# A change to a kernel

A Trainium2 kernel in raw Bass. Each change is traced through the code before it is run; then its result is given, and at the end why.

## The inputs

From the reference program:

~~~python
D_MODEL = 1024
BATCH = 1
SEQ = 512
DEPTH = 1
HEAD_DIM = 64
MIX_WIDTH = D_MODEL
DIFF_VDIM = 2 * HEAD_DIM
DIFF_HEADS = (MIX_WIDTH // 2) // DIFF_VDIM
SB_HEADS = (MIX_WIDTH // 2) // HEAD_DIM
DIFF_QK = DIFF_HEADS * 2 * HEAD_DIM
DIFF_V = DIFF_HEADS * DIFF_VDIM
SB_W = SB_HEADS * HEAD_DIM
IN_COLS = 2 * DIFF_QK + DIFF_V + 3 * SB_W
Q_BLOCK = 128
N_GROUPS = 4
EXPERTS_PER_GROUP = 8
TOP_K_IN_GROUP = 2
D_EXPERT = 256
N_MOD = 6
EPS = 1e-6
kernel_name = "hymba_diff_stickbreak_hmoe_block"
_drawn_inputs = setup_inputs
def setup_inputs(seed: int = 0) -> dict:
    key = jax.random.key(seed)
    ks = jax.random.split(key, 24)
    f32 = jnp.float32
    L, D, d = DEPTH, D_MODEL, HEAD_DIM
    G, E, F = N_GROUPS, EXPERTS_PER_GROUP, D_EXPERT
    nrm = lambda k, shape, s: jax.random.normal(k, shape, f32) * s
    return {
        "x": nrm(ks[0], (BATCH, SEQ, D), 1.0),
        "c": nrm(ks[1], (BATCH, D), 1.0),
        "w_ada": nrm(ks[2], (L, D, N_MOD * D), 0.5 * D ** -0.5),
        "b_ada": nrm(ks[3], (L, N_MOD * D), 0.02),
        "g_attn": 1.0 + nrm(ks[4], (L, D), 0.05),
        "w_in": nrm(ks[5], (L, D, IN_COLS), D ** -0.5),
        "q_norm_g": 1.0 + nrm(ks[6], (L, d), 0.05),
        "k_norm_g": 1.0 + nrm(ks[7], (L, d), 0.05),
        "lambda_q1": nrm(ks[8], (L, d), 0.1),
        "lambda_k1": nrm(ks[9], (L, d), 0.1),
        "lambda_q2": nrm(ks[10], (L, d), 0.1),
        "lambda_k2": nrm(ks[11], (L, d), 0.1),
        "diff_out_g": 1.0 + nrm(ks[12], (L, DIFF_VDIM), 0.05),
        "sb_out_g": 1.0 + nrm(ks[13], (L, d), 0.05),
        "w_out": nrm(ks[14], (L, MIX_WIDTH, D), MIX_WIDTH ** -0.5),
        "g_ffn": 1.0 + nrm(ks[15], (L, D), 0.05),
        "w_group": nrm(ks[16], (L, D, G), D ** -0.5),
        "b_group": nrm(ks[17], (L, G), 0.01),
        "w_erouter": nrm(ks[18], (L, G, D, E), D ** -0.5),
        "b_expert": nrm(ks[19], (L, G, E), 0.01),
        "w1": nrm(ks[20], (L, G, E, D, F), D ** -0.5),
        "w3": nrm(ks[21], (L, G, E, D, F), D ** -0.5),
        "w2": nrm(ks[22], (L, G, E, F, D), F ** -0.5),
    }
def setup_inputs(seed=0):
    import zlib
    import numpy as np
    out = dict(_drawn_inputs(seed))
    spreads = {}
    factors = {'g_attn': 3.439,
     'q_norm_g': 6.832,
     'k_norm_g': 7.317,
     'lambda_q1': 4.368,
     'lambda_k1': 8.0,
     'lambda_q2': 8.0,
     'diff_out_g': 5.338,
     'sb_out_g': 4.548,
     'g_ffn': 3.164,
     'b_group': 8.0,
     'b_expert': 8.0}
    for name, (base, spread) in spreads.items():
        noise = np.random.default_rng([zlib.crc32(name.encode()), seed]).standard_normal(out[name].shape)
        drawn = base * np.exp(spread * noise) if base else spread * noise
        out[name] = __import__('jax').numpy.asarray(drawn.astype(out[name].dtype))
    for name, factor in factors.items():
        out[name] = (out[name] * factor).astype(out[name].dtype)
    return out
~~~

## The kernel

This version passes the check below. Parts that the changes do not touch are left out, as marked.

~~~python
from contextlib import ExitStack
import concourse.bass as bass
from concourse import mybir
F32 = mybir.dt.float32
F32R = mybir.dt.float32r
BF16 = mybir.dt.bfloat16
F16 = mybir.dt.float16
I32 = mybir.dt.int32
ALU = mybir.AluOpType
ACT = mybir.ActivationFunctionType
X = mybir.AxisListType.X
P = 128
T = 512
D = 1024
NT = T // P
KD = D // P
# ... lines 17 to 19 left out
G = 4
EG = 8
# ... lines 22 to 28 stand in the diff
NQOV = (MAXOV + 1) // 2
NCOL = NQ + NQOV
R = 3
SKIP = 60000
# ... lines 33 to 77 left out
def hymba_block(nc, x, c, w_ada, b_ada, g_attn, w_in, q_norm_g, k_norm_g, lambda_q1, lambda_k1,
# ... lines 79 to 85 left out
    y_dram = nc.dram_tensor("pair_rows", (2 * T, D), F32, kind="Internal").ap()
    with ExitStack() as ctx:
        def sb(name, shape, dt=F32):
            return ctx.enter_context(nc.sbuf_tensor(name, shape, dt))
# ... lines 90 to 95 left out
        def sem(name):
            return ctx.enter_context(nc.semaphore(name))
# ... lines 98 to 102 left out
        mixT = sb("mixT", [P, KD, T])
        gates = sb("gates", [P, 2, D])
        alibi = sb("alibi", [P, DH, T])
# ... lines 106 to 119 stand in the diff
        w_hi = rounded("w_hi", [P, KD, 512], "work", 4096)
        w_hi_spare = rounded("w_hi_spare", [P, KD, P], "work", 3072)
# ... lines 122 to 139 left out
        x2T = work[:, 2048:4096].rearrange("p (r k) -> p r k", r=2)
        onehot = work[:, 2048:2560].bitcast(F16).rearrange("p (c s) -> p c s", c=2 * NT)
        pair_table = work[:, 2560:2560 + 2 * NCOL]
        rows = work[:, 4096:6144].rearrange("p (r k) -> p r k", r=2)
# ... lines 144 to 149 stand in the diff
        spread = rt[:, 256:256 + T].rearrange("p (t s) -> p t s", t=NT)
        collect = rt[:, 256 + T:256 + 2 * T].rearrange("p (t k) -> p t k", t=NT)
        place_w = rt[:, 1424:1432]
# ... lines 153 to 171 left out
        masks = rt[:, 1200:1392].bitcast(BF16).rearrange("p (k t e) -> p k t e", k=3, t=NT)
# ... lines 173 to 177 left out
        at = [0]
        def cols(n):
            at[0] += n
            return small[:, at[0] - n:at[0]]
# ... lines 182 to 184 left out
        mod = cols(32).rearrange("p (v k) -> p v k", v=4)
        gqk, out_g = cols(2), cols(2)
        eps = cols(1)
        ssx, rx, ss2, r2 = cols(4), cols(4), cols(4), cols(4)
        lam, neglam = cols(4), cols(1)
        mx, nmx, lsum, rl = (cols(4).rearrange("p (r m) -> p r m", r=2) for _ in range(4))
        sso, ro = cols(16).rearrange("p (r k) -> p r k", r=2), cols(16).rearrange("p (r k) -> p r k", r=2)
# ... lines 192 to 201 stand in the diff
        c_in, params_in, gate_bias_in = sem("c_in"), sem("params_in"), sem("gate_bias_in")
        wr_ready, x_again, early_in = sem("wr_ready"), sem("x_again"), sem("early_in")
# ... lines 204 to 227 left out
        pair_sq, pair_sums, pair_rstd, pair_mix = (sem(n) for n in ("pair_sq", "pair_sums", "pair_rstd", "pair_mix"))
# ... lines 229 to 235 stand in the diff
        plan_ready = sem("plan_ready")
# ... lines 237 to 251 left out
        eps_ready, consts_dve, lam_exp = sem("eps_ready"), sem("consts_dve"), sem("lam_exp")
# ... lines 253 to 271 left out
        scale_w = [stage[:, 2, :].rearrange("p (k n) -> p k n", k=4),
# ... lines 273 to 286 stand in the diff
                           w_erouter[:, g].rearrange("l (p k) e -> (l p) (k e)", k=KD)))
# ... lines 288 to 315 left out
        def _(sp):
# ... lines 317 to 328 left out
            for n in range(8):
# ... lines 330 to 341 left out
                src = in_v[:, :, n * 512:(n + 1) * 512] if n < 6 else out_v[:, 4 * (n - 6):4 * (n - 6) + 4, :]
# ... lines 343 to 388 left out
            sp.wait_ge(y_stored[1], 16 * (NQ // 2 - 1))
            sp.wait_ge(y_stored[0], nq * 16 + 16 * (NQ // 2))
            for t in range(NT):
                dst, src = fin_pair(t), y_dram.rearrange("(k t p) n -> t p k n", k=2, p=P)[t]
                if t < NT - 1:
                    sp.dma_start(dst, src).then_inc(pairs_in[t], 16)
                else:
                    sp.dma_start(dst[:, :, 0:512], src[:, :, 0:512]).then_inc(pairs_in[t], 16)
                    sp.dma_start(dst[:, :, 512:1024], src[:, :, 512:1024]).then_inc(pairs_tail, 16)
# ... lines 398 to 404 left out
        def _(pool):
            chain = [0]
            def link(ins):
                chain[0] += 1
                ins.then_inc(pool_chain, 1)
                pool.wait_ge(pool_chain, chain[0])
            g = nc.gpsimd
            link(g.memset(consts[:, 0, :], 1.0))
            g.affine_select(out=ident, in_=ident, pattern=[[-1, P]], compare_op=ALU.is_equal, fill=0.0,
                            base=0, channel_multiplier=1).then_inc(consts_ready, 1)
            link(g.memset(negtri[:].bitcast(F32), -1.0))
            g.affine_select(out=negtri[:], in_=negtri[:].bitcast(F32), pattern=[[-1, P]], compare_op=ALU.is_ge, fill=0.0,
                            base=0, channel_multiplier=1).then_inc(consts_ready, 1)
            g.memset(negones[:].bitcast(F32), -1.0).then_inc(consts_ready, 1)
            link(g.memset(ident_bf, 1.0))
            g.affine_select(out=ident_bf, in_=ident_bf, pattern=[[-1, P]], compare_op=ALU.is_equal, fill=0.0,
                            base=0, channel_multiplier=1).then_inc(consts_ready, 1)
            link(g.memset(later_bf, -1e30))
            g.affine_select(out=later_bf, in_=later_bf, pattern=[[-1, P]], compare_op=ALU.is_ge, fill=0.0,
                            base=0, channel_multiplier=1).then_inc(consts_ready, 1)
            link(g.memset(tri_bf[:], 1.0))
            g.affine_select(out=tri_bf[:], in_=tri_bf[:], pattern=[[1, P]], compare_op=ALU.is_gt, fill=0.0,
                            base=0, channel_multiplier=-1).then_inc(consts_ready, 1)
            link(g.iota(ramp, pattern=[[-1, T]], base=3 * P, channel_multiplier=1))
            for h in range(DH):
                slope = 2.0 ** (-8.0 * (h + 1) / DH)
# ... lines 431 to 436 stand in the diff
            g.tensor_copy(b_iota, ints[:, 32:32 + 2 * NQOV]).then_inc(memset_ready, 1)
            link(g.iota(ints[:, 72:80], pattern=[[-1, 8]], base=8, channel_multiplier=0))
            g.tensor_copy(rev, ints[:, 72:80]).then_inc(memset_ready, 1)
            link(g.iota(ints[:, 48:56], pattern=[[T, 2], [P, NT]], base=1, channel_multiplier=1))
            g.tensor_copy(pair_id, ints[:, 48:56]).then_inc(memset_ready, 1)
            for v in range(GATE_A, GATE_F + 1):
                for i in range(4):
# ... lines 444 to 447 left out
                    if n == 2:
                        for k in range(6, KD):
                            pool.wait_ge(hT_hi_ready, KD)
                            g.tensor_tensor(hT_lo[:, k, :], hT[:, k, :], hT_hi[:, k, :].bitcast(F32),
                                            ALU.subtract).then_inc(hT_lo_pool, 1)
                        pool.wait_ge(shift_used, 4)
# ... lines 454 to 461 stand in the diff
                for u, vec in enumerate((GATE_A, GATE_F)):
# ... lines 463 to 465 left out
            for w in range(2 * NT - 1):
                pool.wait_ge(y_scaled, w + 1)
                xh = xr[:, w // 2, (w % 2) * 512:(w % 2) * 512 + 512]
# ... lines 469 to 474 stand in the diff
            pool.wait_ge(rows_zero, 1)
# ... lines 476 to 487 left out
            for q in range(NQ):
                if q + 3 < NQ:
                    pool.wait_ge(eT_done, q + 2)
# ... lines 491 to 496 stand in the diff
            pool.wait_ge(plan_ready, 1)
            nq = pool.value_load(plan[0:1, 2 * NQOV:2 * NQOV + 1], min_val=0, max_val=NQOV)
            for m in range(NQOV):
                with pool.If(nq > m):
                    pool.wait_ge(y_stored[0], 16 * (NQ // 2 + m))
                    gather(NQ + m, 0)
                    pool.wait_ge(ysb_ready, NQ + m)
                    scatter(NQ + m, 0)
        @block.scalar
        def _(act):
            chain = [0]
            def link(ins):
                chain[0] += 1
                ins.then_inc(act_chain, 1)
                act.wait_ge(act_chain, chain[0])
# ... lines 512 to 519 left out
            for t in range(NT):
# ... lines 521 to 524 left out
                a.activation(xn[:, t, :], xr[:, t, :], ACT.Copy, scale=rx[:, t:t + 1]).then_inc(xn_ready, 1)
            def w_round(n):
# ... lines 527 to 532 left out
                a.activation(hi, raw, ACT.Copy).then_inc(w_hi_ready, 1)
# ... lines 534 to 543 left out
            def qk_evac(n):
# ... lines 545 to 547 left out
                src = banks[:, job_no[("qk", n)] % 2, :]
# ... lines 549 to 556 left out
            def job_evac(job):
                n = job_no[job]
                src = banks[:, n % 2, :]
# ... lines 560 to 638 left out
            for s in range(STEPS):
# ... lines 640 to 659 left out
                for f in range(DH):
                    if s == fin_step(f):
                        out_rstd(f)
# ... lines 663 to 668 stand in the diff
                link(a.activation(r2[:, t:t + 1], ss2[:, t:t + 1], ACT.Ln, bias=eps, scale=1.0 / D))
                link(a.activation(r2[:, t:t + 1], r2[:, t:t + 1], ACT.Exp, scale=-0.5))
                if t >= 2:
                    act.wait_ge(xn_stored, 16 * t)
                a.activation(xnb[:, t % 2, :].rearrange("p (k j) -> p k j", k=KD),
                             xr[:, t, :].rearrange("p (j k) -> p k j", k=KD), ACT.Copy,
                             scale=r2[:, t:t + 1]).then_inc(xnb_ready, 1)
                act.wait_ge(xnb_ready, t + 1)
                act.dma_start(xn_dram[t * P:(t + 1) * P, :], xnb[:, t % 2, :]).then_inc(xn_stored, 16)
            act.wait_ge(g_exp_in, 1)
            a.activation(exp_g, exp_g, ACT.Exp).then_inc(g_exp, 1)
            act.wait_ge(d_in, 1)
# ... lines 681 to 687 left out
            def gate_pair(n):
# ... lines 689 to 691 left out
                a.activation(geT, banks[:, 3, 0:FC * P], ACT.Copy).then_inc(geT_ready, 1)
# ... lines 693 to 700 left out
            for t in range(1, NT - 1):
                act.wait_ge(pairs_in[t], 16)
                a.activation(fin_pair(t)[:, 1, :], fin_pair(t)[:, 1, :], ACT.Copy,
                             scale=wpair[:, 1, t:t + 1]).then_inc(fin_a, 1)
            t = NT - 1
            for half, arrived in enumerate((pairs_in[t], pairs_tail)):
                act.wait_ge(arrived, 16)
                second = fin_pair(t)[:, 1, half * 512:half * 512 + 512]
                a.activation(second, second, ACT.Copy, scale=wpair[:, 1, t:t + 1]).then_inc(fin_a, 1)
        @block.vector
        def _(dve):
            chain = [0]
            def link(ins):
                chain[0] += 1
                ins.then_inc(dve_chain, 1)
                dve.wait_ge(dve_chain, chain[0])
# ... lines 717 to 735 left out
                    dve.wait_ge(used, k + 1)
# ... lines 737 to 743 stand in the diff
            dve.wait_ge(silu_c, 1)
            first_sums(0, shift_w, shift_used)
            first_sums(1, scale_w, scale_used)
            def ada_quarter(vec, i):
# ... lines 748 to 753 left out
                n, src, arrived, value = quarter(vec, i)
                dve.wait_ge(arrived, value)
                link(accumulate(acc[:, vec % 2, :], src[:, 0, :], 2 * i, i == 0))
                if i == 3 and vec in (SHIFT_F, SCALE_F):
                    last_by_col(by_col[:, vec - SHIFT_F, :], acc[:, vec % 2, :], src[:, 1, :]).then_inc(ada_used, 1)
                else:
                    accumulate(acc[:, vec % 2, :], src[:, 1, :], 2 * i + 1, False).then_inc(ada_used, 1)
                dve.wait_ge(ada_used, n + 1)
            def w_rest(n):
                raw, hi, lo, _, _ = split_chunk(n)
                dve.wait_ge(w_hi_ready, n + 1)
                v.tensor_tensor(lo, raw, hi.bitcast(F32), ALU.subtract).then_inc(w_split, 1)
# ... lines 766 to 777 left out
            for k in range(6):
                dve.wait_ge(hT_hi_ready, k + 1)
                v.tensor_tensor(hT_lo[:, k, :], hT[:, k, :], hT_hi[:, k, :].bitcast(F32),
                                ALU.subtract).then_inc(hT_lo_dve, 1)
# ... lines 782 to 806 left out
            def job_evac(job):
                n = job_no[job]
                src = banks[:, n % 2, :]
                if job[0] == "gate":
# ... lines 811 to 813 left out
                    v.tensor_tensor(dst, src, dst, ALU.add).then_inc(bank_free[n % 2], 1)
                elif job[0] == "col":
                    dve.wait_ge(job_done, n + 1)
                    w = job[1]
                    v.tensor_tensor(mod[:, w, :], src[:, 0:8], b_col[:, w, :], ALU.add).then_inc(bank_free[n % 2], 1)
                    dve.wait_ge(bank_free[n % 2], freed[job][1])
# ... lines 820 to 831 stand in the diff
                job_evac(job)
# ... lines 833 to 920 left out
            def copy_x2T(t):
                dve.wait_ge(fT_done, t + 1)
                if t >= 2:
                    dve.wait_ge(logits_done, t - 1)
                v.tensor_copy(x2T[:, t % 2, :], banks[:, 6:8, :].rearrange("p b k -> p (b k)")).then_inc(x2T_ready, 1)
            for w in range(2 * NT):
# ... lines 927 to 933 left out
                if w >= 4 and w < 2 * NT - 1:
                    copy_x2T(w - 4)
            dve.wait_ge(y_scaled, 2 * NT)
# ... lines 937 to 1045 stand in the diff
            link(v.tensor_scalar(plan[0:1, 0:2 * NQOV], nover, float(E - 1), None, ALU.min))
            last = plan[0:1, 2 * NQOV:2 * NQOV + 1]
            link(v.tensor_scalar(last, incl[0:1, E - 1:E], 1.0, None, ALU.add))
            v.tensor_scalar(last, last, 1, None, ALU.logical_shift_right).then_inc(plan_ready, 1)
# ... lines 1050 to 1057 left out
            def modulate(n, r):
                dve.wait_ge(eT_done, n)
                dst = heT[:, r, :].rearrange("p (k t) -> p k t", k=KD)
                src = banks[:, 0:2, :].rearrange("p b (k t) -> p (b k) t", t=P)
                v.tensor_tensor(dst, src, mod[:, 3, :].unsqueeze(2).to_broadcast([P, KD, P]), ALU.mult).then_inc(he_mul, 1)
                dve.wait_ge(he_mul, n)
                v.tensor_tensor(dst, dst, mod[:, 2, :].unsqueeze(2).to_broadcast([P, KD, P]), ALU.add).then_inc(heT_ready, 1)
# ... lines 1065 to 1072 left out
            def modulate_first():
# ... lines 1074 to 1076 left out
                src = banks[:, 0, :].rearrange("p (k t) -> p k t", t=P)
                v.tensor_tensor(dst, src, mod[:, 3, 0:half].unsqueeze(2).to_broadcast([P, half, P]), ALU.mult).then_inc(he_mul, 1)
                dve.wait_ge(he_mul, 1)
                v.tensor_tensor(dst, dst, mod[:, 2, 0:half].unsqueeze(2).to_broadcast([P, half, P]), ALU.add).then_inc(heT_ready, 1)
# ... lines 1081 to 1087 stand in the diff
            link(ins)
            for t in range(NT):
                ins = v.scalar_tensor_tensor(out=spread[:, t, :], in0=onehot[:, NT + t, :], scalar=place_w[:, NT + t:NT + t + 1],
# ... lines 1091 to 1110 left out
            with dve.If(nq > 0):
                with dve.Fori(0, nq) as m:
                    modulate(m + (NQ + 1), 0)
                    gated(m + NQ)
                    dve.wait_ge(y_stored[0], m * 16 + 16 * (NQ // 2))
                    y_evac(m + NQ, 0)
            gated(nq + NQ)
            dve.wait_ge(y_stored[1], 16 * (NQ // 2 - 1))
# ... lines 1119 to 1144 left out
        @block.tensor
# ... lines 1146 to 1152 stand in the diff
            def column_sums(v, used):
# ... lines 1154 to 1175 left out
            def run(job, part=None):
                ks = range(KD) if part is None else range(part * KD // 2, (part + 1) * KD // 2)
                n = job_no[job]
                bank = banks[:, n % 2, :]
# ... lines 1180 to 1188 left out
                elif kind == "col":
                    v = job[1] + 1
                    pe.wait_ge(ada_used, 4 * (v - 1))
                    for k in range(KD):
                        ins = mm(bank[:, k:k + 1], by_col[:, v - SHIFT_F, k * P:(k + 1) * P],
                                 ones[:, 0:1], start=(k == 0), stop=True, skip_group_check=True)
                elif kind == "shift_router":
# ... lines 1196 to 1202 stand in the diff
                pe.wait_ge(sq_ready, n + 1)
                if n >= 2:
                    pe.wait_ge(rqk_ready, n - 1)
                mm(banks[:, 2 + n % 2, :], halves, sqb[:, n % 2, :], start=True, stop=True).then_inc(norm_done, 1)
# ... lines 1207 to 1399 left out
            def rows_T(t):
                pe.wait_ge(x2_ready, 2 * t + 2)
                if t >= 1:
                    pe.wait_ge(x2T_ready, t)
                for k in range(KD):
                    ins = nc.tensor.transpose(banks[:, 6 + k // 4, (k % 4) * P:(k % 4 + 1) * P],
                                              xr[:, t, :].rearrange("p (j k) -> p k j", k=KD)[:, k, :], ident)
# ... lines 1407 to 1418 stand in the diff
            out_proj(3, range(7))
# ... lines 1420 to 1430 left out
            pe.wait_ge(masks_ready, 1)
            for t in range(NT):
                for j in range(t + 1):
                    mm(banks[:, 0, t * E:(t + 1) * E], tri_bf[:] if j == t else ones_bf[:], masks[:, 2, j, :],
                       start=(t == 0), stop=(j == t), skip_group_check=True)
            for j in range(NT):
# ... lines 1437 to 1444 stand in the diff
            def expert_T(n, arrived, r):
# ... lines 1446 to 1570 left out
~~~

## The check

Each version is built for the chip and then run in the instruction-level simulator with its race detector on. The run must end, and the outputs must be finite and agree with the reference within bounds. A version can fail by a data race, a semaphore race, a deadlock, NaN or inf, wrong values, a read of memory that it has not written, or a refusal by the build. The simulator fills memory that was never written with NaN and refuses most reads of bytes that still belong to an earlier tile. The race detector takes semaphore waits and drains, with what follows from them, as order. Queue order serves between TensorE's matmuls and transposes, except in the row-tile case below; on another engine it does not order a compute instruction's write after an earlier compute instruction's read, whatever the distance. It also counts as data races, when nothing orders them, two engines on one PSUM bank and 32-partition quadrant, reads included; two matmuls from different row tiles of one tiling mode into one bank and quadrant; and two Pool instructions in which different Q7 cores both read or both write the same 16 partitions, the cores being counted from each operand's start partition. A wait on an engine's compute instruction covers its earlier compute instructions. Most reads of SBUF or PSUM bytes last written under another tensor's name are refused, padding included.

## Change 1, to the kernel above

~~~diff
--- before.py
+++ after.py
@@ -22,7 +22,8 @@
 E = G * EG
 F = 256
 FC = F // P
-NR = G + G * EG
+GP = EG
+NR = GP + G * EG
 C = 64
 MAXOV = 2 * T // (C + 1)
 NQ = E // 2
@@ -106,14 +107,14 @@
         work = placed_sb("work", [P, 8192])
         obuf = sb("obuf", [P, 4, T])
         consts = placed_sb("consts", [P, 6, P])
-        wr = sb("wr", [P, KD, NR])
+        wr = sb("wr", [P, KD, G + E])
         wrA = sb("wrA", [P, KD, NR])
-        small = sb("small", [P, 296])
+        small = sb("small", [P, 264])
         router_row = sb("router_row", [1, 2, NR])
         tri_bf = sb("tri_bf", [P, P], BF16)
         ones_bf = sb("ones_bf", [P, P], BF16)
         tables = sb("tables", [P, 2, NCOL], I32)
-        ints = sb("ints", [P, 96], I32)
+        ints = sb("ints", [P, 80], I32)
         plan = sb("plan", [1, 2 * NQOV + 2], I32)
         hT_hi = rounded("hT_hi", [P, KD, T], "xr")
         hT_lo = rounded("hT_lo", [P, KD, T], "hT")
@@ -144,6 +145,7 @@
         heT = work[:, 0:2048].rearrange("p (r k) -> p r k", r=2)
         ysb = work[:, 2048:4096].rearrange("p (r k) -> p r k", r=2)
         slot_iota, slot_int = work[:, 6144:6144 + P], work[:, 6400:6400 + P].bitcast(I32)
+        over_base, zero32, col_base = work[:, 6272:6304], work[:, 6304:6336], work[:, 6336:6336 + NCOL]
         gact, ge_act = work[:, 6144:6144 + F], work[:, 6144 + F:6144 + 2 * F]
         rt = work[:, 6656:8192]
         geT = rt[:, 0:FC * P]
@@ -192,10 +194,9 @@
         wpair = cols(8).rearrange("p (k t) -> p k t", k=2)
         rev = cols(8)
         e64 = cols(32)
-        zero32 = cols(32)
         pair_id = cols(8)
         b_iota = cols(2 * NQOV)
-        assert at[0] <= 296
+        assert at[0] <= 264
         banks = ctx.enter_context(nc.psum_tensor("banks", [P, 8, 512], F32))
         zps = [banks[:, 3 * r:3 * r + 3, :].rearrange("p b k -> p (b k)") for r in range(2)]
         x_in = [sem(f"x_in{t}") for t in range(NT)]
@@ -229,7 +230,7 @@
         y_done, y_scaled, x2_ready = sem("y_done"), sem("y_scaled"), sem("x2_ready")
         xnb_ready, xn_stored, fT_done, x2T_ready, logits_done = (sem(n) for n in (
             "xnb_ready", "xn_stored", "fT_done", "x2T_ready", "logits_done"))
-        wrA_ready = sem("wrA_ready")
+        wrA_ready, x2T_act, scatter_ready = sem("wrA_ready"), sem("x2T_act"), sem("scatter_ready")
         g_exp_in, g_exp, d_in, d_exp = sem("g_exp_in"), sem("g_exp"), sem("d_in"), sem("d_exp")
         masks_ready, rank_done, onehot_ready, table_done, table_ready = (sem(n) for n in (
             "masks_ready", "rank_done", "onehot_ready", "table_done", "table_ready"))
@@ -273,14 +274,14 @@
                    stage[:, 1, :].rearrange("p (k n) -> p k n", k=4)]
         def row(v):
             return v.rearrange("l n -> (l n)").partition_broadcast(P)
-        wr_raw = wrA[:].rearrange("p k r -> p (k r)")
+        wr_raw = wrA[:].rearrange("p k r -> p (k r)")[:, 0:KD * (G + E)]
         params = [
             (b_col[:, 2:4, :], b_cols_v[:, SHIFT_F:SCALE_F + 1, :]),
             (g_col[:, 1, :], g_ffn.rearrange("l (p k) -> (l p) k", k=KD)),
             (out_g[:, 0:1], diff_out_g.rearrange("l (p o) -> (l p) o", o=1)),
             (wr_raw[:, 0:KD * G], w_group.rearrange("l (p k) g -> (l p) (k g)", k=KD)),
             (router_row[0:1, 0, 0:G], b_group),
-            (router_row[0:1, 0, G:NR], b_expert.rearrange("l g e -> l (g e)")),
+            (router_row[0:1, 0, GP:NR], b_expert.rearrange("l g e -> l (g e)")),
         ]
         for g in range(G):
             params.append((wr_raw[:, KD * (G + g * EG):KD * (G + (g + 1) * EG)],
@@ -431,6 +432,7 @@
                 link(g.tensor_scalar(alibi[:, h, :], ramp, -slope, None, ALU.mult))
                 g.affine_select(out=alibi[:, h, :], in_=alibi[:, h, :], pattern=[[-1, T]], compare_op=ALU.is_ge,
                                 fill=-1e30, base=3 * P, channel_multiplier=1).then_inc(alibi_ready, 1)
+            g.memset(router_row[0:1, 1, G:GP], -1e30).then_inc(memset_ready, 1)
             link(g.iota(ints[:, 0:32], pattern=[[C, E]], base=0, channel_multiplier=0))
             g.tensor_copy(e64, ints[:, 0:32]).then_inc(memset_ready, 1)
             link(g.iota(ints[:, 32:32 + 2 * NQOV], pattern=[[1, 2 * NQOV]], base=0, channel_multiplier=0))
@@ -454,8 +456,10 @@
                         g.memset(nought, 0.0).then_inc(zero_ready, 1)
                         pool.wait_ge(params_in, 16 * N_PARAMS)
                         g.tensor_copy(wr[:, :, 0:G], wr_raw[:, 0:KD * G].rearrange("p (k g) -> p k g", g=G))
-                        g.tensor_copy(wr[:, :, G:NR].rearrange("p k (g e) -> p g k e", g=G),
+                        g.tensor_copy(wr[:, :, G:G + E].rearrange("p k (g e) -> p g k e", g=G),
                                       wr_raw[:, KD * G:].rearrange("p (g k e) -> p g k e", g=G, k=KD)).then_inc(wr_ready, 1)
+                        pool.wait_ge(wr_ready, 1)
+                        g.memset(wrA[:, :, G:GP], 0.0).then_inc(wr_ready, 1)
                     if n >= 2:
                         pool.wait_ge(ada_used, n - 1)
                     g.dma_start(dst, ada_v[:, 2 * i:2 * i + 2, v * D:(v + 1) * D]).then_inc(arrived, 16)
@@ -469,6 +473,8 @@
                 g.tensor_tensor(xh, xh, obuf[:, w % 2, :], ALU.add).then_inc(x2_ready, 1)
             link(g.iota(slot_int, pattern=[[1, P]], base=0, channel_multiplier=0))
             g.tensor_copy(slot_iota, slot_int).then_inc(memset_ready, 1)
+            link(g.iota(ints[:, 0:NCOL], pattern=[[P, NCOL]], base=0, channel_multiplier=0))
+            g.tensor_copy(col_base, ints[:, 0:NCOL]).then_inc(memset_ready, 1)
             g.memset(rows, 0.0).then_inc(rows_zero, 1)
             pool.wait_ge(table_ready, 1)
             pool.wait_ge(xn_stored, 16 * NT)
@@ -491,6 +497,7 @@
                     gather(q + 3, (q + 3) % 2)
                 if q == 0:
                     pool.wait_ge(zero_stored, 16)
+                    pool.wait_ge(scatter_ready, 1)
                 if q < NQ - 1:
                     pool.wait_ge(ysb_ready, q + 1)
                     scatter(q, q % 2)
@@ -663,6 +670,10 @@
                     if s == fin_step(f) + 2:
                         mix_evac(f)
             for t in range(NT):
+                if t == NT - 1:
+                    act.wait_ge(fT_done, NT)
+                    act.wait_ge(logits_done, NT - 2)
+                    a.activation(x2T[:, (NT - 1) % 2, 512:1024], banks[:, 7, :], ACT.Copy).then_inc(x2T_act, 1)
                 act.wait_ge(x2_ready, 2 * t + 2)
                 link(a.activation(obuf[:, 2:4, :].rearrange("p a b -> p (a b)"), xr[:, t, :], ACT.Square,
                                   accum_out=ss2[:, t:t + 1]))
@@ -737,7 +748,6 @@
             v.memset(eps, EPS).then_inc(eps_ready, 1)
             v.memset(ones, 1.0).then_inc(consts_dve, 1)
             v.memset(ones_bf[:], 1.0).then_inc(consts_dve, 1)
-            v.memset(zero32, 0.0).then_inc(consts_dve, 1)
             link(v.memset(halves, 0.0))
             v.memset(halves[0:HD, 0:HD], 1.0).then_inc(consts_dve, 1)
             v.memset(halves[HD:P, HD:P], 1.0).then_inc(consts_dve, 1)
@@ -820,12 +830,15 @@
                     if w == 3:
                         link(v.scalar_tensor_tensor(out=mod[:, 3, :], in0=mod[:, 3, :], scalar=1.0,
                                                     in1=g_col[:, 1, :], op0=ALU.add, op1=ALU.mult))
-                        dve.wait_ge(wr_ready, 1)
-                        v.tensor_tensor(wrA[:], wr[:], mod[:, 3, :].unsqueeze(2).to_broadcast([P, KD, NR]),
+                        dve.wait_ge(wr_ready, 2)
+                        v.tensor_tensor(wrA[:, :, 0:G], wr[:, :, 0:G], mod[:, 3, :].unsqueeze(2).to_broadcast([P, KD, G]),
                                         ALU.mult).then_inc(wrA_ready, 1)
+                        v.tensor_tensor(wrA[:, :, GP:NR], wr[:, :, G:G + E],
+                                        mod[:, 3, :].unsqueeze(2).to_broadcast([P, KD, E]), ALU.mult).then_inc(wrA_ready, 1)
                 elif job[0] == "shift_router":
                     dve.wait_ge(job_done, n + 1)
-                    v.tensor_tensor(router_row[0:1, 1, :], src[0:1, 0:NR], router_row[0:1, 0, :],
+                    v.tensor_tensor(router_row[0:1, 1, 0:G], src[0:1, 0:G], router_row[0:1, 0, 0:G], ALU.add)
+                    v.tensor_tensor(router_row[0:1, 1, GP:NR], src[0:1, G:G + E], router_row[0:1, 0, GP:NR],
                                     ALU.add).then_inc(bank_free[n % 2], 1)
             w_rest(12)
             for job in head_jobs:
@@ -937,109 +950,123 @@
             dve.wait_ge(x2_ready, 2 * NT - 1)
             xh = xr[:, NT - 1, 512:1024]
             v.tensor_tensor(xh, xh, obuf[:, (2 * NT - 1) % 2, :], ALU.add).then_inc(x2_ready, 1)
-            copy_x2T(NT - 1)
-            n32 = NT * 32
-            lg = rt[:, 0:NT * NR].rearrange("p (t r) -> p t r", t=NT)
-            o1 = NT * NR
-            gsel = rt[:, o1:o1 + 16].rearrange("p (t g) -> p t g", t=NT)
-            gkey = rt[:, o1 + 16:o1 + 32].rearrange("p (t g) -> p t g", t=NT)
+            lg = rt[:, 0:NT * NR].rearrange("p (r j) -> p r j", j=EG)
+            top1, top2 = rt[:, 160:180], rt[:, 180:196]
+            key1, key2 = rt[:, 196:216], rt[:, 216:232]
+            first = rt[:, 232:392].rearrange("p (r j) -> p r j", j=EG)
+            hot1 = rt[:, 392:552].rearrange("p (r j) -> p r j", j=EG)
+            rest = rt[:, 552:680].rearrange("p (r j) -> p r j", j=EG)
+            second = rt[:, 680:808].rearrange("p (r j) -> p r j", j=EG)
+            hot2 = rt[:, 808:936].rearrange("p (r j) -> p r j", j=EG)
+            hots = rt[:, 936:1064]
+            rank = rt[:, 1064:1192].rearrange("p (t e) -> p t e", t=NT)
+            ov = rt[:, 232:360].rearrange("p (t e) -> p t e", t=NT)
+            sel = rt[:, 680:936]
+            extra, incl, obase = (rt[:, 552 + 32 * n:584 + 32 * n] for n in range(3))
+            diff = rt[:, 1440:1456].rearrange("p (t g) -> p t g", t=NT)
+            gsum, ggate, den = (rt[:, 1456 + 4 * n:1460 + 4 * n] for n in range(3))
+            common = rt[:, 232:232 + NR]
             ge = exp_g.rearrange("p (t g) -> p t g", t=NT)
-            prod = rt[:, o1 + 64:o1 + 64 + n32].rearrange("p (t g j) -> p t g j", t=NT, g=G)
-            o2 = o1 + 64 + n32
-            esel = rt[:, o2:o2 + 32].rearrange("p (t j) -> p t j", t=NT)
-            key = rt[:, o2 + 32:o2 + 64].rearrange("p (t j) -> p t j", t=NT)
-            oh = [rt[:, o2 + 64 + 32 * k:o2 + 96 + 32 * k].rearrange("p (t j) -> p t j", t=NT) for k in range(2)]
-            o3 = o2 + 128
-            sc = [rt[:, o3 + 4 * n:o3 + 4 * n + 4] for n in range(10)]
-            gmax, kmax, gsum, ggate, m1, m2, den = sc[:7]
             dlt = exp_d
-            o4 = o3 + 40
-            rank = rt[:, o4:o4 + n32].rearrange("p (t e) -> p t e", t=NT)
-            ov = rt[:, o4 + n32:o4 + 2 * n32].rearrange("p (t e) -> p t e", t=NT)
-            sel = rt[:, o4 + 2 * n32:o4 + 3 * n32].rearrange("p (t e) -> p t e", t=NT)
-            o5 = o4 + 3 * n32
-            cnt, extra, incl, obase = (rt[:, o5 + 32 * n:o5 + 32 * n + 32] for n in range(4))
-            posf = rt[:, o5 + 128:o5 + 136].rearrange("p (k t) -> p k t", k=2)
-            assert o5 + 136 <= 1536 - 8
-            def b3(ap, n):
-                return ap.unsqueeze(2).to_broadcast([P, NT, n])
-            def first_max(src, n, keybuf, onehot):
-                link(v.tensor_reduce(kmax, src, X, ALU.max))
-                link(v.tensor_tensor(keybuf, src, b3(kmax, n), ALU.is_equal))
-                link(v.tensor_tensor(keybuf, keybuf, rev[:, 8 - n:8].unsqueeze(1).to_broadcast([P, NT, n]), ALU.mult))
-                link(v.tensor_reduce(den, keybuf, X, ALU.max))
-                link(v.tensor_tensor(onehot, keybuf, b3(den, n), ALU.is_equal))
-            dve.wait_ge(memset_ready, 5)
+            def by_tile(ap):
+                return ap.rearrange("p (t r) j -> p t (r j)", t=NT)
+            def experts(ap):
+                return by_tile(ap)[:, :, GP:NR]
+            def group_rows(ap):
+                return ap.rearrange("p (t r) -> p t r", t=NT)
+            def spread_rows(ap, n):
+                return ap.unsqueeze(2).to_broadcast([P, n, EG])
+            gsel = by_tile(hot1)[:, :, 0:G]
+            def add_shift(t):
+                return v.scalar_tensor_tensor(out=by_tile(lg)[:, t, :], in0=banks[:, 5, t * NR:(t + 1) * NR],
+                                              scalar=r2[:, t:t + 1], in1=common, op0=ALU.mult, op1=ALU.add)
+            dve.wait_ge(memset_ready, 7)
+            dve.wait_ge(logits_done, NT - 1)
+            v.memset(zero32, 0.0)
+            v.tensor_scalar(over_base, e64, -1.0, float((E - 1) * C), ALU.mult, ALU.add)
+            link(v.tensor_copy(common, banks[:, 5, NT * NR:(NT + 1) * NR]))
+            dve.wait_ge(xnb_ready, NT - 1)
+            for t in range(NT - 1):
+                ins = add_shift(t)
+            link(ins)
+            dve.wait_ge(fT_done, NT)
+            dve.wait_ge(logits_done, NT - 2)
+            v.tensor_copy(x2T[:, (NT - 1) % 2, 0:512], banks[:, 6, :]).then_inc(x2T_ready, 1)
             dve.wait_ge(logits_done, NT)
-            common = prod.rearrange("p t g j -> p (t g j)")[:, 0:NR]
-            link(v.tensor_copy(common, banks[:, 5, NT * NR:(NT + 1) * NR]))
             dve.wait_ge(xnb_ready, NT)
-            for t in range(NT):
-                ins = v.scalar_tensor_tensor(out=lg[:, t, :], in0=banks[:, 5, t * NR:(t + 1) * NR],
-                                             scalar=r2[:, t:t + 1], in1=common, op0=ALU.mult, op1=ALU.add)
-            link(ins)
-            first_max(lg[:, :, 0:G], G, gkey, gsel)
-            v.tensor_tensor(ge, lg[:, :, 0:G], b3(kmax, G), ALU.subtract).then_inc(g_exp_in, 1)
-            link(v.tensor_tensor(prod, lg[:, :, G:NR].rearrange("p t (g j) -> p t g j", g=G),
-                                 gsel.unsqueeze(3).to_broadcast([P, NT, G, EG]), ALU.mult))
-            link(v.tensor_reduce(esel, prod.rearrange("p t g j -> p t j g"), X, ALU.add))
-            first_max(esel, EG, key, oh[0])
-            link(v.tensor_copy(m1, kmax))
-            link(v.scalar_tensor_tensor(out=esel, in0=oh[0], scalar=-1e30, in1=esel, op0=ALU.mult, op1=ALU.add))
-            first_max(esel, EG, key, oh[1])
-            v.tensor_tensor(dlt, kmax, m1, ALU.subtract).then_inc(d_in, 1)
-            for k in range(2):
-                ins = v.tensor_tensor(masks[:, k, :, :].rearrange("p t (g j) -> p t g j", g=G),
-                                      gsel.unsqueeze(3).to_broadcast([P, NT, G, EG]),
-                                      oh[k].unsqueeze(2).to_broadcast([P, NT, G, EG]), ALU.mult)
-            link(ins)
-            v.tensor_tensor(masks[:, 2, :, :], masks[:, 0, :, :], masks[:, 1, :, :], ALU.add).then_inc(masks_ready, 1)
+            link(add_shift(NT - 1))
+            link(v.tensor_reduce(top1, lg, X, ALU.max))
+            link(v.tensor_tensor(first, lg, spread_rows(top1, 20), ALU.is_equal))
+            link(v.tensor_tensor(first, first, rev.unsqueeze(1).to_broadcast([P, 20, EG]), ALU.mult))
+            link(v.tensor_reduce(key1, first, X, ALU.max))
+            link(v.tensor_tensor(hot1, first, spread_rows(key1, 20), ALU.is_equal))
+            link(v.scalar_tensor_tensor(out=rest.rearrange("p (t g) j -> p t (g j)", t=NT), in0=experts(hot1), scalar=-1e30,
+                                        in1=experts(lg), op0=ALU.mult, op1=ALU.add))
+            link(v.tensor_reduce(top2, rest, X, ALU.max))
+            link(v.tensor_tensor(second, rest, spread_rows(top2, 16), ALU.is_equal))
+            link(v.tensor_tensor(second, second, rev.unsqueeze(1).to_broadcast([P, 16, EG]), ALU.mult))
+            link(v.tensor_reduce(key2, second, X, ALU.max))
+            link(v.tensor_tensor(hot2, second, spread_rows(key2, 16), ALU.is_equal))
+            hot2_t = hot2.rearrange("p (t g) j -> p t (g j)", t=NT)
+            hots_t = hots.rearrange("p (t e) -> p t e", t=NT)
+            link(v.tensor_tensor(hots_t, hot2_t, experts(hot1), ALU.add))
+            def of_group(k, src):
+                return v.tensor_tensor(masks[:, k, :, :].rearrange("p t (g j) -> p t g j", g=G),
+                                       src.rearrange("p t (g j) -> p t g j", g=G),
+                                       gsel.unsqueeze(3).to_broadcast([P, NT, G, EG]), ALU.mult)
+            of_group(2, hots_t).then_inc(masks_ready, 1)
+            of_group(0, experts(hot1))
+            of_group(1, hot2_t)
+            v.tensor_tensor(ge, by_tile(lg)[:, :, 0:G], group_rows(top1)[:, :, 0:1].to_broadcast([P, NT, G]),
+                            ALU.subtract).then_inc(g_exp_in, 1)
+            link(v.tensor_tensor(diff, group_rows(top2), group_rows(top1)[:, :, 1:1 + G], ALU.subtract))
+            link(v.tensor_tensor(diff, diff, gsel, ALU.mult))
+            v.tensor_reduce(dlt, diff, X, ALU.add).then_inc(d_in, 1)
+            n32 = NT * E
+            ranks = banks[:, 0, 0:n32].rearrange("p (t e) -> p t e", t=NT)
             dve.wait_ge(rank_done, 1)
-            v.tensor_copy(rank, banks[:, 0, 0:n32].rearrange("p (t e) -> p t e", t=NT))
+            v.tensor_tensor(rank, ranks, e64.unsqueeze(1).to_broadcast([P, NT, E]), ALU.add)
             link(v.tensor_scalar(ints[:, 0:32], banks[:, 0, n32:n32 + 32], float(C - 1), None, ALU.add))
             link(v.tensor_scalar(ints[:, 0:32], ints[:, 0:32], C.bit_length() - 1, None, ALU.arith_shift_right))
-            link(v.tensor_copy(cnt, ints[:, 0:32]))
-            link(v.tensor_scalar(extra, cnt, -1.0, 0.0, ALU.add, ALU.max))
+            link(v.tensor_scalar(extra, ints[:, 0:32], -1.0, 0.0, ALU.add, ALU.max))
             link(v.tensor_tensor_scan(incl, extra, zero32, 0.0, ALU.add, ALU.add))
             link(v.tensor_tensor(obase, incl, extra, ALU.subtract))
-            link(v.tensor_scalar(obase, obase, float(E - 1), float(C), ALU.add, ALU.mult))
-            v.tensor_tensor(obase, obase, e64, ALU.subtract)
-            link(v.tensor_scalar(ov, rank, float(C), None, ALU.is_ge))
-            v.tensor_tensor(ov, ov, obase.unsqueeze(1).to_broadcast([P, NT, E]), ALU.mult)
-            link(v.tensor_tensor(rank, rank, e64.unsqueeze(1).to_broadcast([P, NT, E]), ALU.add))
+            link(v.scalar_tensor_tensor(out=obase, in0=obase, scalar=float(C), in1=over_base, op0=ALU.mult, op1=ALU.add))
+            link(v.scalar_tensor_tensor(out=ov, in0=ranks, scalar=float(C), in1=obase.unsqueeze(1).to_broadcast([P, NT, E]),
+                                        op0=ALU.is_ge, op1=ALU.mult))
             link(v.tensor_tensor(rank, rank, ov, ALU.add))
-            v.tensor_tensor(sel, rank, masks[:, 0, :, :], ALU.mult)
-            link(v.tensor_tensor(ov, rank, masks[:, 1, :, :], ALU.mult))
-            v.tensor_reduce(posf[:, 0, :], sel, X, ALU.add)
-            link(v.tensor_reduce(posf[:, 1, :], ov, X, ALU.add))
-            posi, lo_i = ints[:, 80:88], ints[:, 88:96]
-            pos2 = rt[:, o5 + 128:o5 + 136]
-            link(v.tensor_copy(posi, pos2))
+            rank_f = rank.rearrange("p t e -> p (t e)")
+            link(v.tensor_tensor(sel.rearrange("p (k c) -> p k c", k=2), rank_f.unsqueeze(1).to_broadcast([P, 2, n32]),
+                                 masks[:, 0:2, :, :].rearrange("p k t e -> p k (t e)"), ALU.mult))
+            posf, posi, hi_i, lo_i = rt[:, 1472:1480], ints[:, 56:64], ints[:, 72:80], ints[:, 64:72]
+            link(v.tensor_reduce(posf, sel.rearrange("p (c e) -> p c e", e=E), X, ALU.add))
+            link(v.tensor_copy(posi, posf))
+            v.tensor_scalar(hi_i, posi, 4096 - P, None, ALU.bitwise_and)
             link(v.tensor_scalar(lo_i, posi, P - 1, None, ALU.bitwise_and))
-            link(v.tensor_scalar(posi, posi, P.bit_length() - 1, None, ALU.logical_shift_right))
-            lof, hif = cnt[:, 0:8], cnt[:, 8:16]
-            link(v.tensor_copy(lof, lo_i))
-            link(v.tensor_copy(hif, posi))
-            dve.wait_ge(logits_done, NT)
-            v.tensor_tensor(onehot, slot_iota.unsqueeze(1).to_broadcast([P, 2 * NT, P]),
-                            lof.unsqueeze(2).to_broadcast([P, 2 * NT, P]), ALU.is_equal)
+            v.tensor_copy(rt[:, 1480:1488], lo_i)
+            link(v.tensor_copy(rt[:, 1488:1496], hi_i))
+            lof, hif = rt[:, 1480:1488], rt[:, 1488:1496]
             hot_col = rt[:, 0:NT * NCOL].bitcast(F16).rearrange("p (c q) -> p c q", c=2 * NT)
-            link(v.tensor_tensor(hot_col, slot_iota[:, 0:NCOL].unsqueeze(1).to_broadcast([P, 2 * NT, NCOL]),
+            link(v.tensor_tensor(hot_col, col_base.unsqueeze(1).to_broadcast([P, 2 * NT, NCOL]),
                                  hif.unsqueeze(2).to_broadcast([P, 2 * NT, NCOL]), ALU.is_equal))
             v.tensor_tensor(hot_col, hot_col, pair_id.unsqueeze(2).to_broadcast([P, 2 * NT, NCOL]),
                             ALU.mult).then_inc(onehot_ready, 1)
-            dve.wait_ge(onehot_ready, 1)
+            for k in range(2):
+                v.tensor_tensor(onehot[:, k * NT:(k + 1) * NT, :], slot_iota.unsqueeze(1).to_broadcast([P, NT, P]),
+                                lof[:, k * NT:(k + 1) * NT].unsqueeze(2).to_broadcast([P, NT, P]),
+                                ALU.is_equal).then_inc(onehot_ready, 1)
+            dve.wait_ge(onehot_ready, 3)
             dve.wait_ge(table_done, 1)
             found, free = pair_table[:, 0:NCOL], pair_table[:, NCOL:2 * NCOL]
-            link(v.tensor_copy(found, banks[:, 1, 0:NCOL]))
-            link(v.tensor_scalar(free, found, 0.0, float(SKIP), ALU.is_equal, ALU.mult))
-            link(v.scalar_tensor_tensor(out=found, in0=found, scalar=-1.0, in1=free, op0=ALU.add, op1=ALU.add))
-            v.tensor_copy(tables[:, 1, :], found)
+            held = banks[:, 1, 0:NCOL]
+            link(v.tensor_scalar(free, held, 0.0, float(SKIP), ALU.is_equal, ALU.mult))
+            link(v.scalar_tensor_tensor(out=found, in0=held, scalar=-1.0, in1=free, op0=ALU.add, op1=ALU.add))
             link(v.tensor_scalar(free, found, float(T), float(-T), ALU.is_ge, ALU.mult))
             v.tensor_tensor(tables[:, 0, :], found, free, ALU.add).then_inc(table_ready, 1)
-            dve.wait_ge(table_ready, 1)
+            v.tensor_copy(tables[:, 1, :], found).then_inc(scatter_ready, 1)
+            dve.wait_ge(scatter_ready, 1)
             over = rt[0:1, 0:2 * NQOV * E].rearrange("p (b e) -> p b e", e=E)
-            nover = sel[0:1, 0, 0:2 * NQOV]
+            nover = sel[0:1, 0:2 * NQOV]
             link(v.tensor_tensor(over, incl[0:1, :].unsqueeze(1).to_broadcast([1, 2 * NQOV, E]),
                                  b_iota[0:1, :].unsqueeze(2).to_broadcast([1, 2 * NQOV, E]), ALU.is_le))
             link(v.tensor_reduce(nover, over, X, ALU.add))
@@ -1081,7 +1108,7 @@
             dve.wait_ge(fT_done, NT)
             dve.wait_ge(xn_stored, 16 * NT)
             modulate_first()
-            link(v.scalar_tensor_tensor(out=place_w, in0=hif, scalar=float(NQ - 1), in1=wpair.rearrange("p k t -> p (k t)"),
+            link(v.scalar_tensor_tensor(out=place_w, in0=hif, scalar=float((NQ - 1) * P), in1=wpair.rearrange("p k t -> p (k t)"),
                                         op0=ALU.is_equal, op1=ALU.mult))
             for t in range(NT):
                 ins = v.tensor_scalar(spread[:, t, :], onehot[:, t, :], place_w[:, t:t + 1], None, ALU.mult)
@@ -1146,7 +1173,7 @@
         def _(pe):
             mm = nc.tensor.matmul
             pe.wait_ge(consts_ready, 6)
-            pe.wait_ge(consts_dve, 5)
+            pe.wait_ge(consts_dve, 4)
             def x_T(t, k):
                 return nc.tensor.transpose(banks[:, XT_BANK[k], t * P:(t + 1) * P],
                                            xn[:, t, :].rearrange("p (j k) -> p k j", k=KD)[:, k, :], ident)
@@ -1196,7 +1223,7 @@
                     wait_freed(("col", 2))
                     pe.wait_ge(wr_ready, 1)
                     for k in range(KD):
-                        ins = mm(bank[0:1, 0:NR], mod[:, 2, k:k + 1], wr[:, k, :], start=(k == 0), stop=(k == KD - 1))
+                        ins = mm(bank[0:1, 0:G + E], mod[:, 2, k:k + 1], wr[:, k, :], start=(k == 0), stop=(k == KD - 1))
                 if part != 0:
                     ins.then_inc(job_done, 1)
             def qk_norm(n):
@@ -1407,12 +1434,15 @@
                 ins.then_inc(fT_done, 1)
             def logits(t):
                 if t == 0:
-                    pe.wait_ge(wrA_ready, 1)
+                    pe.wait_ge(wrA_ready, 2)
+                    pe.wait_ge(memset_ready, 1)
                 pe.wait_ge(x2T_ready, t + 1)
                 if t == 0:
                     mm(banks[:, 5, NT * NR:(NT + 1) * NR], ones[0:1, :], router_row[0:1, 1, :], start=True, stop=True,
                        skip_group_check=True)
                 for k in range(KD):
+                    if t == NT - 1 and k == KD // 2:
+                        pe.wait_ge(x2T_act, 1)
                     ins = mm(banks[:, 5, t * NR:(t + 1) * NR], x2T[:, t % 2, k * P:(k + 1) * P], wrA[:, k, :],
                              start=False, stop=(k == KD - 1), skip_group_check=True)
                 ins.then_inc(logits_done, 1)
@@ -1437,8 +1467,9 @@
                 ins = mm(banks[:, 0, NT * E:NT * E + E], ones_bf[:], masks[:, 2, j, :], start=False, stop=(j == NT - 1),
                          skip_group_check=True)
             ins.then_inc(rank_done, 1)
-            pe.wait_ge(onehot_ready, 1)
             for n in range(2 * NT):
+                if n % NT == 0:
+                    pe.wait_ge(onehot_ready, n // NT + 2)
                 ins = mm(banks[:, 1, 0:NCOL], onehot[:, n, :], rt[:, 0:NT * NCOL].bitcast(F16)[:, n * NCOL:(n + 1) * NCOL],
                          start=(n == 0), stop=(n == 2 * NT - 1))
             ins.then_inc(table_done, 1)
~~~

### Trace

1. Hunks in order.
   - `GP = EG` gives 8 and `NR` goes from 36 to 40. `wr` keeps 36 columns and `wrA` gets 40.
   - `small` shrinks to 264 and `ints` to 80. `zero32` moves to `work`, beside new `over_base` and `col_base`.
   - New semaphores are `x2T_act` and `scatter_ready`. `wr_raw` and the `b_expert` target are re-cut.
   - Pool gains three memset/iota pieces and a `scatter_ready` wait. ScalarE takes half of the last `x2T` copy from bank 7.
   - VectorE drops a `consts_dve` increment, splits the `wrA` and `router_row` writes, and has its routing rewritten in `rt`.
   - `place_w` compares with `(NQ - 1) * P`. PE waits are renumbered, and `onehot_ready` now counts to 3.

2. Space and build counts. Per partition: `wrA` +128 bytes, `small` -128, `router_row` +64, `ints` -64, so no net growth. Removing `cols(32)` turns a total of at most 296 into at most 264, so the assert holds. Two more semaphores cannot be totalled against the 256 on the core, of which some are reserved, since many declarations are left out.

3. `memset_ready`. The passing code waits for 5: `e64`, `b_iota`, `rev`, `pair_id`, `slot_iota`. Two are added, the `router_row` pad and `col_base`, giving 7, which is what VectorE waits for. The pad memset is the first increment, ahead of `e64`, so the PE's `wait_ge(memset_ready, 1)` is met by it.

4. `consts_dve`. Increments were ones, ones_bf, zero32 and two halves, 5 in all. Now there are 4, and the printed PE wait is 4. Any other wait on it would be in left-out lines.

5. Does the `wrA` pad memset destroy raw weights still being read? `wr_raw` is flat 0:288 of `wrA`, and the pad writes flat 40k+4..40k+8. Pool waits `wr_ready` 1, carried by the second `wr` copy and covering the first. VectorE waits 2 before overwriting `wrA[:, :, 0:G]` and `[:, :, GP:NR]`. All 40 columns are then written; the PE waits `wrA_ready` 2. `router_row` row 1 is likewise covered: 0:4 and 8:40 by VectorE, 4:8 by Pool. Row 0's pad is never written, but both adds skip it. The `shift_router` matmul writes 36 columns and 36 are read.

6. Bank 5 values. The common row sits at 160:200, inside 512 columns. Its matmul has `start=True`; the later ones have `start=False` onto cleared columns and overwrite first, as the Trainium skill's PSUM page states for a clear bit. Pad logits are 0·r2 - 1e30, finite, and cannot win the group row.

7. Last x2T copy: can it deadlock? VectorE has already done `copy_x2T(0..2)` at w = 4, 5, 6 and raised `x2_ready` to 8. It then waits `logits_done` 3. `logits(2)` needs `x2T_ready` 3, which exists. `rows_T(3)` needs `x2_ready` 8 and `x2T_ready` 3, both present. Either PE order therefore proceeds. ScalarE at t=3 waits `fT_done` 4 and `logits_done` 2, neither needing its own t=3 work. VectorE's `xnb_ready` 3 comes from ScalarE t=2. No cycle appears.

8. Do two engines meet in one bank? VectorE reads bank 5 for `common` and `add_shift(0..2)`. The next PE write there is `logits(3)`, behind `x2T_ready` 4, which is raised after `link(ins)` completed those reads. VectorE then reads bank 6 and ScalarE bank 7: different banks. The PE waits `x2T_act` before k=4 of `logits(3)`, so both halves are present. Slot 1 of `x2T` was read by `logits(1)`, covered by `logits_done` 2. `add_shift(3)` waits `logits_done` 4 and `xnb_ready` 4.

9. `rt` layout. lg 0:160, top1 160:180, top2 180:196, key1 196:216, key2 216:232, first 232:392, hot1 392:552, rest 552:680, second 680:808, hot2 808:936, hots 936:1064, rank 1064:1192, masks 1200:1392, place_w 1424:1432. Then diff 1440:1456, sums 1456:1468, posf 1472:1480, lof/hif 1480:1496. No printed overlap. `common` at 232:272 lies under `first`, which is written after `link(add_shift(NT - 1))`. The places of `exp_g` and `exp_d` are left out.

10. Selection. `top1` has 20 rows, five per tile. `rev` is 8..1, so the lowest index wins a tie. `rest` masks the winner by -1e30 in each group; `hot2` takes the second. `gsel` is row 0's first four columns and filters both. `diff` is second minus first, masked and summed into `dlt`, the former `kmax - m1`. `masks[:, 2]` is hots·gsel, and the PE reads only that third. Masks 0 and 1 precede linked instructions before `sel` reads them.

11. Positions. `over_base` = 31·64 - e64 and `obase`·64 + `over_base` matches the old expression. Adding `rank` + e64 gives the same slot. `ov` now reads bank 0 late, with one PSUM input. The PE's next work is the bank 1 table behind `onehot_ready`, after links past `ov`. `sel` (680:936) overwrites second and hot2, whose last reader `of_group(1, hot2_t)` precedes completed links. The reduction to 8 values is in k, t order.

12. High part: `4096 - P` = 3968 keeps bits 7 to 11. The largest position is below 2048 + 1024 = 3072, so nothing is cut. `col_base` holds 128q for q 0..23, and 15·128 = 1920 matches the new `place_w` comparison.

13. `ints`. Pool rewrites 0:24 for `col_base`; the `e64` copy that read 0:32 is covered by later Pool link waits. VectorE's uses at 0:32 and 56:80 follow `memset_ready` 7, so the `rev` copy from 72:80 has finished.

14. `work` 6272:6360. VectorE writes `zero32` and `over_base` after `y_scaled` 8. Pool writes `col_base` after `y_scaled` 7. Could out_proj still read there? Pool already fills 4096:6144, 6144:6272 and 6400:6528 under that order, yet this alone proves nothing about 6336:6360; the w_out operand placement is left out. A row-pitch-1024 half operand there would also cut the zeroed `rows`, so a live reader is unlikely. `slot_int` at 6400 does not overlap. The `gact` overlay comes in the expert phase, behind the gathers and `table_ready`.

15. Table. Increments are hot_col 1, first onehot half 2, second 3. At n=0 the PE waits 2 and at n=4 it waits 3. `onehot` overwrites `x2T` only after `logits_done` 4. `held` is read twice, each linked, before `table_ready` lets the gathers start. `tables[:, 1]` is written afterwards, and Pool waits `scatter_ready` at q = 0 before `scatter(0, 0)`. `over` fills 0:512 after `table_done`, clear of `incl` at 584:616.

16. Weighing. No printed line fails. The riskiest new access is VectorE's early read of bank 5 beside the PE's last logits, closed by `link(ins)` before the `x2T_ready` increment together with `pe.wait_ge(x2T_ready, t + 1)`. Remaining doubt lies in left-out `rt` names, `consts_dve` waits and operand placement. The forecast is a pass.

Verdict before the run: it passes the check (chance of passing: 87 in 100).

### Result

The version passed the check.

## Why change 1 passed

A near version was refused by the build:

~~~text
AssertionError: ran out of SBUF while allocating tensor tables (dt.int32[128, 2, 24]); need 192B, have 160B (base=229184, top=229344)
  line 1595, in kernel: hymba_block(nc, *args)
  line 116, in hymba_block: tables = sb("tables", [P, 2, NCOL], I32)
  line 90, in sb: return ctx.enter_context(nc.sbuf_tensor(name, shape, dt))
~~~

From that version to this one (the hunks that bear on the fault; 9 others are left out):

~~~diff
--- before.py
+++ after.py
@@ -108,12 +108,12 @@
         obuf = sb("obuf", [P, 4, T])
         consts = placed_sb("consts", [P, 6, P])
-        wr = sb("wr", [P, KD, NR])
+        wr = sb("wr", [P, KD, G + E])
         wrA = sb("wrA", [P, KD, NR])
-        small = sb("small", [P, 352])
+        small = sb("small", [P, 264])
         router_row = sb("router_row", [1, 2, NR])
         tri_bf = sb("tri_bf", [P, P], BF16)
         ones_bf = sb("ones_bf", [P, P], BF16)
         tables = sb("tables", [P, 2, NCOL], I32)
-        ints = sb("ints", [P, 96], I32)
+        ints = sb("ints", [P, 80], I32)
         plan = sb("plan", [1, 2 * NQOV + 2], I32)
         hT_hi = rounded("hT_hi", [P, KD, T], "xr")
@@ -146,4 +146,5 @@
         ysb = work[:, 2048:4096].rearrange("p (r k) -> p r k", r=2)
         slot_iota, slot_int = work[:, 6144:6144 + P], work[:, 6400:6400 + P].bitcast(I32)
+        over_base, zero32, col_base = work[:, 6272:6304], work[:, 6304:6336], work[:, 6336:6336 + NCOL]
         gact, ge_act = work[:, 6144:6144 + F], work[:, 6144 + F:6144 + 2 * F]
         rt = work[:, 6656:8192]
@@ -194,9 +195,7 @@
         rev = cols(8)
         e64 = cols(32)
-        zero32 = cols(32)
         pair_id = cols(8)
         b_iota = cols(2 * NQOV)
-        over_base, col_base = cols(32), cols(NCOL)
-        assert at[0] <= 352
+        assert at[0] <= 264
         banks = ctx.enter_context(nc.psum_tensor("banks", [P, 8, 512], F32))
         zps = [banks[:, 3 * r:3 * r + 3, :].rearrange("p b k -> p (b k)") for r in range(2)]
@@ -1036,5 +1039,5 @@
             link(v.tensor_tensor(sel.rearrange("p (k c) -> p k c", k=2), rank_f.unsqueeze(1).to_broadcast([P, 2, n32]),
                                  masks[:, 0:2, :, :].rearrange("p k t e -> p k (t e)"), ALU.mult))
-            posf, posi, hi_i, lo_i = rt[:, 1472:1480], ints[:, 80:88], ints[:, 72:80], ints[:, 88:96]
+            posf, posi, hi_i, lo_i = rt[:, 1472:1480], ints[:, 56:64], ints[:, 72:80], ints[:, 64:72]
             link(v.tensor_reduce(posf, sel.rearrange("p (c e) -> p c e", e=E), X, ALU.add))
             link(v.tensor_copy(posi, posf))
~~~

Space could most easily have broken. In the near version `tables` "need 192B, have 160B" at base 229184, top 229344.

Two sizes before that allocation differ. `wr` goes from `[P, KD, NR]` with NR = 40 (1280 bytes) to `[P, KD, G + E]` (1152), 128 bytes less. `small` goes from 352 to 264 columns, 352 bytes less. The base at `tables` is thus 228704. `tables` ends at 228896, `ints` (80 columns, 320 bytes) at 229216, and `plan` (18 words, 72 bytes) at 229288. That is 56 bytes below the top, or 32 if sizes round up to 32 bytes. The printed names after `plan` come from `rounded`, whose definition is left out, and left-out lines may allocate more, but the build accepted this version.

`small` can shrink because `over_base, zero32, col_base = work[:, 6272:6304], ...` sits in `work` and needs no new bytes. `ints` can shrink because `posi` and `lo_i` moved to `ints[:, 56:64]` and `ints[:, 64:72]`. The deciding rule, the allocator's limit, comes from the message.

Against the earlier passing kernel the printed sizes change by +128 (`wrA`), -128 (`small`), +32 (`router_row`) and -64 (`ints`), 32 bytes less in all.

The trace in hindsight. The forecast was right. Step 2 decided space by comparing with the kernel that passed, and its conclusion holds.

One count there is false: "`router_row` +64". `[1, 2, NR]` gains 2 × 4 words, which is 32 bytes, so the net is 32 bytes less.

Step 14 rested on a guess about w_out operand placement, step 9 on the left-out places of `exp_g` and `exp_d`, and step 4 on possible other `consts_dve` waits. The pass settles these for the simulator, along with the semaphore total that step 2 left open. It shows nothing about a chip.

To carry over. When a change pads one SBUF tensor and adds constants in a nearly full kernel, add up every altered per-partition size in bytes against the version that built. Check too that constants moved into a shared buffer are written after its earlier use.
